# A change to a kernel

A Trainium2 kernel in raw Bass. Each change is traced through the code before it is run; then its result is given, and at the end why.

## The inputs

From the reference program:

~~~python
D_MODEL = 1024
BATCH = 1
SEQ = 1024
DEPTH = 1
CHUNK = 64
Q_BLOCK = 128
N_MIXERS = 3
SB_HEADS = 16
SB_HEAD_DIM = D_MODEL // SB_HEADS
CONV_WIDTH = 3
ML_HEADS = 8
ML_QK_DIM = D_MODEL // (2 * ML_HEADS)
ML_V_DIM = D_MODEL // ML_HEADS
ML_QK_WIDTH = ML_HEADS * ML_QK_DIM
ML_IN_WIDTH = 2 * ML_QK_WIDTH + 2 * D_MODEL + 2 * ML_HEADS
D_FF = ((8 * D_MODEL + 3 * 256 - 1) // (3 * 256)) * 256
N_SB = (DEPTH + 2) // N_MIXERS
N_GC = (DEPTH + 1) // N_MIXERS
N_ML = DEPTH // N_MIXERS
RMS_EPS = 1e-6
kernel_name = "hybrid_stickbreak_conv_mlstm_encoder"
_drawn_inputs = setup_inputs
def setup_inputs(seed: int = 0) -> dict:
    key = jax.random.key(seed)
    ks = jax.random.split(key, 20)
    f32 = jnp.float32
    def dense(k, shape):
        return jax.random.normal(k, shape, f32) * (shape[-2] ** -0.5)
    def gain(k):
        return 1.0 + 0.05 * jax.random.normal(k, (DEPTH, D_MODEL), f32)
    return {
        "x": jax.random.normal(ks[0], (BATCH, SEQ, D_MODEL), f32),
        "ln_mix_pre": gain(ks[1]),
        "ln_mix_post": gain(ks[2]),
        "ln_ffn_pre": gain(ks[3]),
        "ln_ffn_post": gain(ks[4]),
        "sb_w_qkv": dense(ks[5], (N_SB, D_MODEL, 3 * D_MODEL)),
        "sb_w_o": dense(ks[6], (N_SB, D_MODEL, D_MODEL)),
        "gc_w_in": dense(ks[7], (N_GC, D_MODEL, 3 * D_MODEL)),
        "gc_conv_w": jax.random.normal(ks[8], (N_GC, CONV_WIDTH, D_MODEL), f32) * (CONV_WIDTH ** -0.5),
        "gc_conv_b": 0.02 * jax.random.normal(ks[9], (N_GC, D_MODEL), f32),
        "gc_w_out": dense(ks[10], (N_GC, D_MODEL, D_MODEL)),
        "ml_w_in": dense(ks[11], (N_ML, D_MODEL, ML_IN_WIDTH)),
        "ml_b_i": 0.1 * jax.random.normal(ks[12], (N_ML, ML_HEADS), f32),
        "ml_b_f": 3.0 + 0.5 * jax.random.normal(ks[13], (N_ML, ML_HEADS), f32),
        "ml_w_out": dense(ks[14], (N_ML, D_MODEL, D_MODEL)),
        "ffn_w_gu": dense(ks[15], (DEPTH, D_MODEL, 2 * D_FF)),
        "ffn_w_down": dense(ks[16], (DEPTH, D_FF, D_MODEL)),
    }
def setup_inputs(seed=0):
    import zlib
    import numpy as np
    out = dict(_drawn_inputs(seed))
    spreads = {}
    factors = {}
    for name, (base, spread) in spreads.items():
        noise = np.random.default_rng([zlib.crc32(name.encode()), seed]).standard_normal(out[name].shape)
        drawn = base * np.exp(spread * noise) if base else spread * noise
        out[name] = __import__('jax').numpy.asarray(drawn.astype(out[name].dtype))
    for name, factor in factors.items():
        out[name] = (out[name] * factor).astype(out[name].dtype)
    return out
~~~

## The kernel

This version passes the check below. Parts that the changes do not touch are left out, as marked.

~~~python
from contextlib import ExitStack
import concourse.bass as bass
from concourse import mybir
F32 = mybir.dt.float32
F32R = mybir.dt.float32r
ALU = mybir.AluOpType
ACT = mybir.ActivationFunctionType
P = 128
D = 1024
SEQ = 1024
KT = D // P
NT = SEQ // P
HALF = 512
HD = 64
PAIRS = D // (2 * HD)
D_FF = ((8 * D + 3 * 256 - 1) // (3 * 256)) * 256
NF = D_FF // P
# ... lines 18 to 20 left out
UNITS1 = 4 * PAIRS
UNITS = UNITS1 + 3 * NF
SLOTS = 32
# ... lines 24 to 28 left out
CHUNKS = [(r, a, b, n == len(row_chunks(r)) - 1) for r in range(NT) for n, (a, b) in enumerate(row_chunks(r))]
NCH = len(CHUNKS)
# ... lines 31 to 55 left out
def acc_base(p):
    return 6 if isinstance(p, int) and p == 0 else 12 + 22 * (p - 1)
# ... lines 58 to 60 left out
UNIT_OFF = {"q": 0, "wo": 1, "k": 2, "v": 3}
def step_units(p, kind):
    if isinstance(p, int) and p == 0:
        n = {"q": 0, "k": 1, "v": 2}[kind]
        return 6 + 2 * n, 3 + n
    if isinstance(p, int) and p >= PAIRS - 1:
        return acc_base(PAIRS - 1) + 16 * (p - (PAIRS - 1)), unit_base(PAIRS - 1) + p - (PAIRS - 1)
    return acc_base(p) + ACC_OFF[kind], unit_base(p) + UNIT_OFF[kind]
def unit_slot(p, kind):
    if isinstance(p, int):
        return step_units(p, kind)[1] % 2
    return UNIT_OFF[kind] % 2
ACC_END = 12 + 22 * (PAIRS - 2) + 32
# ... lines 74 to 79 stand in the diff
        def sem(name):
            return ctx.enter_context(nc.semaphore(name))
        def alloc(stack, name, shape, dt=F32):
            return stack.enter_context(nc.sbuf_tensor(name, shape, dt))
        hnT_hi = alloc(ctx, "hnT_hi", [P, KT, SEQ], F32R)
        hnT_lo = alloc(ctx, "hnT_lo", [P, KT, SEQ], F32R)
        acc = alloc(ctx, "acc", [P, NT, D])
# ... lines 87 to 91 left out
        ss = alloc(ctx, "ss", [P, 4 * NT])
# ... lines 93 to 95 left out
        with ExitStack() as one:
# ... lines 97 to 110 left out
            with ExitStack() as tr:
# ... lines 112 to 115 left out
                junk_t = alloc(tr, "junk_t", [P, D])
        with ExitStack() as st:
            g_pre_s = alloc(st, "g_pre_s", [P, D])
            hn_s = alloc(st, "hn_s", [P, 2, D])
            junk_s = alloc(st, "junk_s", [P, D])
        with ExitStack() as two:
# ... lines 122 to 124 left out
            sg = alloc(two, "sg", [P, 2, HALF])
# ... lines 126 to 129 left out
        bank = [ctx.enter_context(nc.psum_tensor(f"bank{n}", [P, HALF], F32)) for n in range(8)]
        ACCB = bank[0:2]
        ZB = bank[2:4]
        TB = bank[4:6]
# ... lines 134 to 139 stand in the diff
        raw_in = [sem("raw_in0"), sem("raw_in1")]
        gain_in = sem("gain_in")
        gain2_in = sem("gain2_in")
        gain3_in = sem("gain3_in")
        x_again = [sem("x_again0"), sem("x_again1")]
# ... lines 145 to 147 left out
        w_ready = sem("w_ready")
        sq_done = sem("sq_done")
        ms_done = sem("ms_done")
        rstd_done = sem("rstd_done")
        hn_ready = sem("hn_ready")
# ... lines 153 to 156 left out
        t_lo = sem("t_lo")
        acc_full = sem("acc_full")
        acc_hi = sem("acc_hi")
        acc_free = sem("acc_free")
        z_full = sem("z_full")
# ... lines 162 to 168 left out
        o_lo = sem("o_lo")
        gate_full = sem("gate_full")
        up_full = sem("up_full")
        sg_ready = sem("sg_ready")
        silu_ready = sem("silu_ready")
        prod_ready = sem("prod_ready")
# ... lines 175 to 178 left out
        y_free = sem("y_free")
# ... lines 180 to 182 left out
        x_tiles = x.rearrange("b (t p) d -> p (b t) d", p=P)
# ... lines 184 to 205 left out
        def _(act):
            def split_hi(n, slot, raw_slot, count):
                act.wait_ge(raw_in[raw_slot], count)
                nc.scalar.activation(w_hi[slot], raw[:, raw_slot, :], ACT.Copy).then_inc(w_hi_ready, 1)
            def raw_count(n, parity):
                return 16 * (n // 2 + 1) if isinstance(n, int) else 8 * (n - parity) + 16
# ... lines 212 to 220 left out
            for t in range(NT):
                act.wait_ge(x_tile[t], 16)
                if t:
# ... lines 224 to 248 stand in the diff
                if isinstance(p, int) and p == 0:
                    if kind == "wo":
                        return
                    n = {"q": 4, "k": 5, "v": 6}[kind]
                    act.wait_ge(acc_full, before_count(p, kind))
# ... lines 254 to 258 left out
                else:
                    n = unit_base(p) + UNIT_OFF[kind] + 1
                    par = (UNIT_OFF[kind] + 1) % 2
                    act.wait_ge(acc_full, before_count(p, kind))
                    split_hi(n, par, par, raw_count(n, par))
            def o_copy(p, h, half_q, half):
                sb = 4 * p + 2 * h + half_q
                act.wait_ge(av_done, 2 * NCH * p + NCH * h + (NCH if half_q else 8))
                if not (isinstance(sb, int) and sb == 0 and half == 0):
                    act.wait_ge(o_lo, 2 * sb + half)
# ... lines 269 to 276 stand in the diff
                    if s in T_SLOT:
                        n, kind, h, j = T_SLOT[s]
                        g = t_index(p, n)
                        b = n % 2
                        if kind == "v" and not tail:
                            if not first:
                                act.wait_ge(av_done, 2 * NCH * p)
                            t_hi_copy(g, b, V[:, j:j + 4, :, 0, :],
                                      TB[b][:, :].rearrange("p (k h c) -> p k h c", k=4, h=2))
                        elif kind != "v" and not (kind == "prev" and first):
                            a = av_index(p, kind, h, j)
                            if not (isinstance(a, int) and a < 2):
                                act.wait_ge(av_done, a - 1)
                            w = P * (min(j, 3) + 1 if kind == "lo" else j - 3)
                            t_hi_copy(g, b, AT_hi[:, b, 0:w], TB[b][:, 0:w])
                    if s in Z_SLOT and not tail:
                        h, c = Z_SLOT[s]
                        r, a, e, _ = CHUNKS[c]
                        z = 2 * NCH * p + NCH * h + c
                        R = 16 * p + 8 * h + r
                        if (c == 0 or CHUNKS[c - 1][0] != r) and not (isinstance(R, int) and R < 2):
                            act.wait_ge(row_done, R - 1)
                        act.wait_ge(z_full, z + 1)
                        at = ROW_AT[r] + a - P * r
                        nc.scalar.activation(A[r // 4][:, at:at + e - a], ZB[c % 2][:, 0:e - a],
                                             ACT.Sigmoid, scale=Z_SCALE)
                        nc.scalar.activation(stay[r % 2][:, 1 + a - P * r:1 + e - P * r], ZB[c % 2][:, 0:e - a],
                                             ACT.Sigmoid, scale=-Z_SCALE).then_inc(sig_done, 1)
# ... lines 305 to 342 stand in the diff
                    act.wait_ge(x2_ready, k)
# ... lines 344 to 376 stand in the diff
                base = 6 * g - 2
                def split(off, s, count):
                    act.wait_ge(s, count)
                    n = UNITS1 + base + off
# ... lines 381 to 407 left out
        def _(pool):
# ... lines 409 to 419 left out
            def split_lo(n, slot, raw_slot):
                pool.wait_ge(w_hi_ready, n + 1)
                nc.gpsimd.tensor_tensor(w_lo[slot], raw[:, raw_slot, :], w_hi[slot].bitcast(F32),
                                        ALU.subtract).then_inc(w_ready, 1)
            def inverse_rms(col, count):
                nc.gpsimd.tensor_scalar(ms[:, col:col + 1], ss[:, col:col + 1], 1.0 / D, EPS,
                                        ALU.mult, ALU.add).then_inc(ms_done, 1)
                pool.wait_ge(ms_done, count + 1)
                nc.gpsimd.tensor_tensor(rstd[:, col:col + 1], ms[:, col:col + 1], mhalf[:, :],
                                        ALU.pow).then_inc(rstd_done, 1)
# ... lines 430 to 439 stand in the diff
                tail = slots < SLOTS
                for s in range(slots):
                    if s in Z_SLOT and not tail:
                        h, c = Z_SLOT[s]
                        r, a, _, _ = CHUNKS[c]
                        if a == P * r:
                            pool.wait_ge(sig_done, 2 * NCH * p + NCH * h + c + 1)
                            diag = A[r // 4][:, ROW_AT[r]:ROW_AT[r] + P]
                            nc.gpsimd.tensor_tensor(diag, diag, keep[:, :], ALU.mult)
                            diag = stay[r % 2][:, 1:1 + P]
                            nc.gpsimd.affine_select(out=diag, in_=diag, compare_op=ALU.is_gt, fill=1.0, base=0,
                                                    pattern=[[1, P]], channel_multiplier=-1).then_inc(mask_done, 1)
                    if s % 8 == 1 and not tail:
                        kind = FILL_KIND[s // 8]
                        if isinstance(p, int) and p == 0:
                            if kind != "wo":
                                n = {"q": 4, "k": 5, "v": 6}[kind]
                                split_lo(n, n % 2, n % 2)
                        elif isinstance(p, int) and p == PAIRS - 1:
                            if kind == "wo":
                                split_lo(31, 1, 1)
                        else:
                            q = (UNIT_OFF[kind] + 1) % 2
                            split_lo(unit_base(p) + UNIT_OFF[kind] + 1, q, q)
            step(0, 0, first=True)
            with pool.Fori(0, PAIRS // 2 - 1) as i:
# ... lines 466 to 477 stand in the diff
                    pool.wait_ge(x_again[t % 2], 16 * (t // 2 + 1))
                    nc.gpsimd.tensor_tensor(acc[:, t, :], acc[:, t, :], x_in[:, t % 2, :],
# ... lines 480 to 488 stand in the diff
            def h_lo_chunk(g, e, par, c):
                n = 4 * g + 2 * e + c
                pool.wait_ge(h_hi_ready, n + 1)
# ... lines 492 to 499 stand in the diff
            with pool.Fori(0, (NG - 1) // 2) as i:
                for u in range(2):
                    g, par, m_mod = 2 * i + 1 + u, (1 + u) % 2, (4 + 6 * u) % 3
                    base = UNITS1 + 6 * g - 2
# ... lines 504 to 523 left out
        def _(dve):
# ... lines 525 to 527 left out
            def norm_lo(index, t, half):
                ks, cols = slice(4 * half, 4 * half + 4), slice(t * P, (t + 1) * P)
# ... lines 530 to 532 left out
            for t in range(NT + 1):
                if t < NT:
                    dve.wait_ge(rstd_done, t + 1)
                    if t >= 2:
                        dve.wait_ge(t_full, 2 * (t - 1))
                    nc.vector.scalar_tensor_tensor(out=hn_s[:, t % 2, :], in0=acc[:, t, :],
                                                   scalar=rstd[:, t:t + 1], in1=g_pre_s[:, :],
                                                   op0=ALU.mult, op1=ALU.mult).then_inc(hn_ready, 1)
# ... lines 541 to 572 stand in the diff
                        b = n % 2
                        if kind == "v" and not tail:
                            t_lo_sub(g, V[:, j:j + 4, :, 1, :],
                                     TB[b][:, :].rearrange("p (k h c) -> p k h c", k=4, h=2),
                                     V[:, j:j + 4, :, 0, :])
# ... lines 578 to 598 stand in the diff
                        w = ROW_W[r]
                        st = stay[r % 2]
                        dve.wait_ge(mask_done, R + 1)
                        dve.wait_ge(sig_done, 2 * NCH * p + NCH * h + LAST_CHUNK[r] + 1)
                        nc.vector.tensor_tensor_scan(st[:, 1:1 + w], st[:, 1:1 + w], st[:, 1:1 + w], 1.0,
                                                     ALU.mult, ALU.bypass).then_inc(scan_done, 1)
# ... lines 605 to 607 left out
                    if s in O_SLOT and not (first and O_SLOT[s][0] < 0):
                        dp, h, half_q, half = O_SLOT[s]
                        rows = slice(HD * h, HD * (h + 1))
                        dve.wait_ge(o_half, 8 * (p + dp) + 4 * h + 2 * half_q + half + 1)
                        cols = slice(HALF * half_q + 256 * half, HALF * half_q + 256 * half + 256)
                        nc.vector.tensor_tensor(oT_hi[rows, cols], OB[half_q][0:HD, half * 256:half * 256 + 256],
                                                o_part[rows, :], ALU.add)
                        nc.vector.tensor_tensor(o_part[rows, :], OB[half_q][0:HD, half * 256:half * 256 + 256],
                                                o_part[rows, :], ALU.add).then_inc(o_sum, 1)
# ... lines 617 to 637 stand in the diff
                if 2 <= k <= NT + 1:
                    t = k - 2
                    dve.wait_ge(rstd_done, NT + 2 * t + 3 if t < NT - 1 else 3 * NT)
                    if t >= 2:
                        dve.wait_ge(t_full, T_TRANS + 2 * (t - 1))
                    nc.vector.scalar_tensor_tensor(out=hn_t[:, t % 2, :], in0=acc[:, t, :],
# ... lines 644 to 657 stand in the diff
                for c in range(2):
                    ffn_chunk(0, e, 0, c)
            dve.wait_ge(y_zero, 1)
            def y_add(g, k):
                n = 16 * g + k
                dve.wait_ge(y_full, n + 1)
                cols = slice((k % 2) * HALF, (k % 2 + 1) * HALF)
                nc.vector.tensor_tensor(y[:, k // 2, cols], YB[k % 4][:, :], y[:, k // 2, cols],
                                        ALU.add).then_inc(y_free, 1)
            with dve.Fori(0, (NG - 1) // 2) as i:
                for u in range(2):
                    g, par = 2 * i + 1 + u, (1 + u) % 2
# ... lines 670 to 678 left out
            def finish(t):
# ... lines 680 to 683 left out
                nc.vector.tensor_tensor(y[:, t, :], y[:, t, :], acc[:, t, :], ALU.add).then_inc(out_ready, 1)
            for t in range(NT + 1):
                if t < NT:
                    y_add(NG - 1, 2 * t)
                    y_add(NG - 1, 2 * t + 1)
                if t:
# ... lines 690 to 703 stand in the diff
                if n >= 2:
                    pe.wait_ge(t_lo, n - 1)
                for q in range(4):
                    k = 4 * half + q
# ... lines 708 to 734 stand in the diff
                    dp = 0
                    at = s - AV_LAG
                    if at < 0:
                        dp, at = -1, at + SLOTS
                    if at in T_SLOT and T_SLOT[at][1] != "v" and not (first and (dp < 0 or T_SLOT[at][1] == "prev")):
# ... lines 740 to 749 left out
                        pe.wait_ge(t_lo, t_index(p + dp, n) + 1)
                        v = V[:, j, h, :, :].rearrange("p a c -> p (a c)")
                        nc.tensor.matmul(OB[half_q][:, 0:w], v, AT_hi[:, b, 0:w], start=start, stop=False,
# ... lines 753 to 758 stand in the diff
                        b = n % 2
                        if kind == "v" and not tail:
                            pe.wait_ge(t_lo, g - 1)
                            if n == 4:
                                pe.wait_ge(acc_free, acc_base(p) if not first else 6)
                            for q in range(4):
                                mm = nc.tensor.transpose(TB[b][:, q * P:(q + 1) * P],
                                                         vT[:, (j + q) * P:(j + q + 1) * P], ident[:, :])
                            mm.then_inc(t_full, 1)
                        elif kind != "v" and not (kind == "prev" and first):
# ... lines 769 to 772 left out
                            for q, r in enumerate(rows):
                                at_ = ROW_AT[r] + (j - r) * P
                                mm = nc.tensor.transpose(TB[b][:, q * P:(q + 1) * P],
                                                         A[r // 4][:, at_:at_ + P], ident[:, :])
                            mm.then_inc(t_full, 1)
                    if s in Z_SLOT and not tail:
# ... lines 779 to 786 left out
                        qs, ks = slice(r * P, (r + 1) * P), slice(a, e)
                        dst = ZB[c % 2][:, 0:e - a]
                        nc.tensor.matmul(dst, q_hi[hr, par, qs], k_hi[hr, par, ks], start=True, stop=False)
                        nc.tensor.matmul(dst, q_hi[hr, par, qs], k_lo[hr, par, ks], start=False, stop=False)
# ... lines 791 to 855 stand in the diff
                        wh, wl = w_hi[slots[e]][:, cols], w_lo[slots[e]][:, cols]
                        nc.tensor.matmul(YB[k % 4][:, :], hh, wh, start=(e == 0), stop=False)
# ... lines 858 to 869 stand in the diff
                    base = UNITS1 + 6 * g - 2
# ... lines 871 to 877 stand in the diff
            m = 6 * (NG - 1) + 4
            down(NG - 1, (NG - 1) % 2, [m % 3, (m + 1) % 3], last=True)
def kernel(**inputs):
# ... lines 881 to 891 left out
    wo = [w_o[p * P:(p + 1) * P] for p in range(PAIRS)]
    gate = [col_units(w_gu, f) for f in range(NF)]
    up = [col_units(w_gu, NF + f) for f in range(NF)]
    down = [w_down[f * P:(f + 1) * P] for f in range(NF)]
# ... lines 896 to 917 left out
~~~

## The check

Each version is built for the chip and then run in the instruction-level simulator with its race detector on. The run must end, and the outputs must be finite and agree with the reference within bounds. A version can fail by a data race, a semaphore race, a deadlock, NaN or inf, wrong values, a read of memory that it has not written, or a refusal by the build. The simulator fills memory that was never written with NaN and refuses most reads of bytes that still belong to an earlier tile. The race detector takes semaphore waits and drains, with what follows from them, as order. Queue order serves between TensorE's matmuls and transposes, except in the row-tile case below; on another engine it does not order a compute instruction's write after an earlier compute instruction's read, whatever the distance. It also counts as data races, when nothing orders them, two engines on one PSUM bank and 32-partition quadrant, reads included; two matmuls from different row tiles of one tiling mode into one bank and quadrant; and two Pool instructions in which different Q7 cores both read or both write the same 16 partitions, the cores being counted from each operand's start partition. A wait on an engine's compute instruction covers its earlier compute instructions. Most reads of SBUF or PSUM bytes last written under another tensor's name are refused, padding included.

## Change 1, to the kernel above

~~~diff
--- before.py
+++ after.py
@@ -74,6 +74,10 @@
 T_TRANS = T_START - 4 + T_PER_STEP * PAIRS + 4
 T_END = T_TRANS + 2 * NT
 FILL_KIND = ["q", "wo", "k", "v"]
+O_SLOT = {2: (-1, 1, 0, 0), 3: (-1, 1, 0, 1), 6: (-1, 1, 1, 0), 7: (-1, 1, 1, 1),
+          18: (0, 0, 0, 0), 19: (0, 0, 0, 1), 25: (0, 0, 1, 0), 26: (0, 0, 1, 1)}
+FIRST_ACC = [("q", 0), ("k", 0), ("q", 1), ("k", 1), ("v", 0), ("v", 1)]
+NORM_LAG = 3
 def encoder_layer(nc, x, g_mix_pre, g_mix_post, g_ffn_pre, g_ffn_post, units, out):
     ctx = ExitStack()
     with ctx:
@@ -134,6 +138,7 @@
         OB = bank[6:8]
         GATEB, UPB = ZB, OB
         YB = ACCB + TB
+        FIRST_GATE_B = [ZB[0], ACCB[0], ZB[1], ACCB[1]]
         w_hi = [w_hi01[:, 0, :], w_hi01[:, 1, :], w_hi2[:, :]]
         w_lo = [w_lo01[:, 0, :], w_lo01[:, 1, :], w_lo2[:, :]]
         x_tile = [sem(f"x_tile{t}") for t in range(NT)]
@@ -224,25 +229,23 @@
                     act.wait_ge(sq_done, t)
                 nc.scalar.activation(junk_s[:, :], acc[:, t, :], ACT.Square,
                                      accum_out=ss[:, t:t + 1]).then_inc(sq_done, 1)
-                if t == 1:
+                if t == 3:
                     split_hi(0, 0, 0, 16)
+                if t == 6:
                     split_hi(1, 1, 1, 16)
                 if t >= 2:
                     start_hi(t - 2)
             start_hi(NT - 2)
             start_hi(NT - 1)
-            def qk_hi(index, kind, par, c):
+            def qk_hi(index, kind, par, c, b):
                 act.wait_ge(acc_full, index + 1)
                 dst = q_hi if kind == "q" else k_hi
-                nc.scalar.activation(dst[:, par, c * HALF:(c + 1) * HALF], ACCB[c][:, :],
+                nc.scalar.activation(dst[:, par, c * HALF:(c + 1) * HALF], ACCB[b][:, :],
                                      ACT.Copy).then_inc(acc_hi, 1)
-            for n, kind in enumerate("qkv"):
-                if n:
-                    act.wait_ge(acc_full, 2 * n)
-                    split_hi(n + 1, (n + 1) % 2, (n + 1) % 2, raw_count(n + 1, 0))
-                for c in range(2):
-                    if kind != "v":
-                        qk_hi(2 * n + c, kind, 0, c)
+            for n, (kind, c) in enumerate(FIRST_ACC[:4]):
+                qk_hi(n, kind, 0, c, n % 2)
+                if n >= 2:
+                    split_hi(n, n % 2, n % 2, raw_count(n, 0))
             def split_slot(p, s):
                 st = s // 8
                 kind = FILL_KIND[st]
@@ -269,8 +272,6 @@
                 rows = slice(HD * h, HD * (h + 1))
                 nc.scalar.activation(o_part[rows, :], OB[half_q][HD:P, half * 256:half * 256 + 256],
                                      ACT.Copy).then_inc(o_half, 1)
-            O_SLOT = {2: (-1, 1, 0, 0), 3: (-1, 1, 0, 1), 6: (-1, 1, 1, 0), 7: (-1, 1, 1, 1),
-                      18: (0, 0, 0, 0), 19: (0, 0, 0, 1), 25: (0, 0, 1, 0), 26: (0, 0, 1, 1)}
             def step(p, par, first=False, proj=True, wo=True, slots=SLOTS):
                 for s in range(slots):
                     tail = slots < SLOTS
@@ -305,38 +306,27 @@
                     if proj and s in (4, 8, 20, 24) and not tail:
                         kind = "q" if s < 16 else "k"
                         c = 0 if s % 8 == 4 else 1
-                        qk_hi(step_units(p, kind)[0] + c, kind, 1 - par, c)
+                        qk_hi(step_units(p, kind)[0] + c, kind, 1 - par, c, c)
                     if s in O_SLOT and not (first and O_SLOT[s][0] < 0):
                         dp, h, half_q, half = O_SLOT[s]
                         o_copy(p + dp, h, half_q, half)
                     if s % 8 == 1 and not tail:
                         split_slot(p, s)
+                    if tail and s >= 4:
+                        norm(s - 4)
             step(0, 0, first=True, wo=False)
             with act.Fori(0, PAIRS // 2 - 1) as i:
                 for u in range(2):
                     step(2 * i + 1 + u, (1 + u) % 2)
             step(PAIRS - 1, 1, proj=False)
-            act.wait_ge(z_full, 2 * NCH * PAIRS)
-            act.dma_start(g_post_t[:, :], g_mix_post.partition_broadcast(P)).then_inc(gain2_in, 16)
-            act.dma_start(g_ffn_t[:, :], g_ffn_pre.partition_broadcast(P)).then_inc(gain2_in, 16)
-            for t in range(2):
-                act.dma_start(x_in[:, t, :], x_tiles[:, t, :]).then_inc(x_again[t], 16)
-            step(PAIRS, 0, proj=False, slots=8)
             def split_at(m, waits):
                 for s, v in waits:
                     act.wait_ge(s, v)
                 split_hi(UNITS1 + m, m % 3, m % 2, 16 * ((UNITS1 + m) // 2 + 1))
-            def square(src, index):
-                if index != NT:
-                    act.wait_ge(sq_done, index)
-                nc.scalar.activation(junk_t[:, :], src, ACT.Square,
-                                     accum_out=ss[:, index:index + 1]).then_inc(sq_done, 1)
-            split_at(0, [(acc_full, ACC_END - 16)])
-            for k in range(NT + 3):
+            def norm(k):
                 if k < NT:
                     act.wait_ge(acc_free, ACC_END - 16 + 2 * (k + 1))
-                    nsq = NT + (2 * k - 1 if k else 0)
-                    act.wait_ge(sq_done, nsq)
+                    act.wait_ge(sq_done, NT + (2 * k - 1 if k else 0))
                     nc.scalar.activation(junk_t[:, :], acc[:, k, :], ACT.Square,
                                          accum_out=ss[:, NT + k:NT + k + 1]).then_inc(sq_done, 1)
                 if 1 <= k <= NT:
@@ -344,33 +334,44 @@
                     if k + 1 < NT:
                         act.dma_start(x_in[:, (k + 1) % 2, :], x_tiles[:, k + 1, :]
                                       ).then_inc(x_again[(k + 1) % 2], 16)
-                    nsq = NT + 2 * k if k < NT else 3 * NT - 1
-                    act.wait_ge(sq_done, nsq)
+                    act.wait_ge(sq_done, NT + 2 * k if k < NT else 3 * NT - 1)
                     nc.scalar.activation(junk_t[:, :], acc[:, k - 1, :], ACT.Square,
                                          accum_out=ss[:, 2 * NT + k - 1:2 * NT + k]).then_inc(sq_done, 1)
-                if k >= 3:
-                    t = k - 3
+                if k >= NORM_LAG:
+                    t = k - NORM_LAG
                     for half in range(2):
                         n = T_TRANS + 2 * t + half
                         t_hi_copy(n, n % 2, hnT_hi[:, 4 * half:4 * half + 4, t * P:(t + 1) * P],
                                   TB[n % 2][:, :].rearrange("p (k c) -> p k c", k=4))
+            act.wait_ge(z_full, 2 * NCH * PAIRS)
+            act.dma_start(g_post_t[:, :], g_mix_post.partition_broadcast(P)).then_inc(gain2_in, 16)
+            act.dma_start(g_ffn_t[:, :], g_ffn_pre.partition_broadcast(P)).then_inc(gain2_in, 16)
+            for t in range(2):
+                act.dma_start(x_in[:, t, :], x_tiles[:, t, :]).then_inc(x_again[t], 16)
+            step(PAIRS, 0, proj=False, slots=8)
+            for k in range(4, NT + NORM_LAG):
+                if k == 4:
+                    split_at(0, [(acc_full, ACC_END - 16)])
+                if k == NT:
+                    split_at(1, [(acc_full, ACC_END)])
+                if k == NT + 1:
+                    split_at(2, [])
+                norm(k)
             act.dma_start(g_out[:, :], g_ffn_post.partition_broadcast(P)).then_inc(gain3_in, 16)
             def ffn_chunk(g, e, par, c):
                 n = 4 * g + 2 * e + c
                 act.wait_ge(up_full, n + 1)
                 if not (isinstance(n, int) and n < 2):
                     act.wait_ge(h_ready, n - 1)
-                nc.scalar.activation(sg[:, c, :], GATEB[c][:, :], ACT.Sigmoid).then_inc(sg_ready, 1)
+                gate_b = FIRST_GATE_B[2 * e + c] if isinstance(g, int) and g == 0 else GATEB[c]
+                nc.scalar.activation(sg[:, c, :], gate_b[:, :], ACT.Sigmoid).then_inc(sg_ready, 1)
                 act.wait_ge(prod_ready, n + 1)
                 nc.scalar.activation(h_hi[:, par, e, c * HALF:(c + 1) * HALF], sg[:, c, :],
                                      ACT.Copy).then_inc(h_hi_ready, 1)
-            split_at(1, [(acc_full, ACC_END)])
-            split_at(2, [])
-            split_at(3, [(gate_full, 2)])
-            for c in range(2):
-                ffn_chunk(0, 0, 0, c)
+            ffn_chunk(0, 0, 0, 0)
+            split_at(3, [(gate_full, 3)])
+            ffn_chunk(0, 0, 0, 1)
             split_at(4, [(up_full, 2)])
-            split_at_5 = [(gate_full, 4)]
             for c in range(2):
                 ffn_chunk(0, 1, 0, c)
             def ffn_step(g, par, m_mod):
@@ -430,10 +431,9 @@
             for t in range(NT):
                 pool.wait_ge(sq_done, t + 1)
                 inverse_rms(t, t)
-                if t == 2:
+                if t == 4:
                     split_lo(0, 0, 0)
-                if t == 5:
-                    split_lo(1, 1, 1)
+            split_lo(1, 1, 1)
             split_lo(2, 0, 0)
             split_lo(3, 1, 1)
             def step(p, par, first=False, proj=True, slots=SLOTS):
@@ -466,12 +466,14 @@
                 for u in range(2):
                     step(2 * i + 1 + u, (1 + u) % 2)
             step(PAIRS - 1, 1, proj=False)
-            step(PAIRS, 0, slots=8)
-            split_lo(UNITS1, 0, 0)
-            for k in range(NT + 2):
+            for k in range(NT + 1):
                 if k < NT:
-                    pool.wait_ge(sq_done, NT + (2 * k if k else 0) + (1 if k == 0 else 0))
+                    pool.wait_ge(sq_done, NT + (2 * k if k else 1))
                     inverse_rms(NT + k, NT + (2 * k - 1 if k else 0))
+                if k == 4:
+                    split_lo(UNITS1, 0, 0)
+                if k == NT:
+                    split_lo(UNITS1 + 1, 1, 1)
                 if 1 <= k <= NT:
                     t = k - 1
                     pool.wait_ge(mix_scaled, t + 1)
@@ -480,9 +482,7 @@
                                             ALU.add).then_inc(x2_ready, 1)
                     pool.wait_ge(sq_done, NT + 2 * k + 1 if k < NT else 3 * NT)
                     inverse_rms(2 * NT + t, NT + 2 * k if k < NT else 3 * NT - 1)
-            split_lo(UNITS1 + 1, 1, 1)
             split_lo(UNITS1 + 2, 2, 0)
-            split_lo(UNITS1 + 3, 0, 1)
             pool.wait_ge(hn_ready, 2 * NT)
             pool.wait_ge(t_lo, T_END)
             nc.gpsimd.memset(y[:, :, :], 0.0).then_inc(y_zero, 1)
@@ -492,8 +492,9 @@
                 cols = slice(c * HALF, (c + 1) * HALF)
                 nc.gpsimd.tensor_tensor(h_lo[:, par, e, cols], sg[:, c, :], h_hi[:, par, e, cols].bitcast(F32),
                                         ALU.subtract).then_inc(h_ready, 1)
-            for c in range(2):
-                h_lo_chunk(0, 0, 0, c)
+            h_lo_chunk(0, 0, 0, 0)
+            split_lo(UNITS1 + 3, 0, 1)
+            h_lo_chunk(0, 0, 0, 1)
             split_lo(UNITS1 + 4, 1, 0)
             for c in range(2):
                 h_lo_chunk(0, 1, 0, c)
@@ -541,32 +542,48 @@
                 if t:
                     norm_lo(2 * t - 2, t - 1, 0)
                     norm_lo(2 * t - 1, t - 1, 1)
-            dve.wait_ge(hn_ready, NT)
-            for t in range(NT):
-                nc.vector.memset(acc[:, t, :], 0.0)
-            def qk_lo(index, hi_count, kind, par, c):
+            def qk_lo(hi_count, kind, par, c, b):
                 dve.wait_ge(acc_hi, hi_count)
                 hi, lo = (q_hi, q_lo) if kind == "q" else (k_hi, k_lo)
                 cols = slice(c * HALF, (c + 1) * HALF)
-                nc.vector.tensor_tensor(lo[:, par, cols], ACCB[c][:, :], hi[:, par, cols].bitcast(F32),
+                nc.vector.tensor_tensor(lo[:, par, cols], ACCB[b][:, :], hi[:, par, cols].bitcast(F32),
                                         ALU.subtract).then_inc(acc_free, 1)
             def v_copy(index, c):
                 dve.wait_ge(acc_full, index + 1)
                 nc.vector.tensor_copy(vT[:, c * HALF:(c + 1) * HALF], ACCB[c][:, :]).then_inc(acc_free, 1)
-            for n, kind in enumerate("qk"):
-                for c in range(2):
-                    qk_lo(2 * n + c, 2 * n + c + 1, kind, 0, c)
+            for n, (kind, c) in enumerate(FIRST_ACC[:4]):
+                qk_lo(n + 1, kind, 0, c, n % 2)
+            dve.wait_ge(hn_ready, NT)
+            for t in range(NT):
+                nc.vector.memset(acc[:, t, :], 0.0)
             v_copy(4, 0)
             def out_add(index, t, c):
                 dve.wait_ge(acc_full, index + 1)
                 cols = slice(c * HALF, (c + 1) * HALF)
                 nc.vector.tensor_tensor(acc[:, t, cols], ACCB[c][:, :], acc[:, t, cols],
                                         ALU.add).then_inc(acc_free, 1)
-            O_SLOT = {2: (-1, 1, 0, 0), 3: (-1, 1, 0, 1), 6: (-1, 1, 1, 0), 7: (-1, 1, 1, 1),
-                      18: (0, 0, 0, 0), 19: (0, 0, 0, 1), 25: (0, 0, 1, 0), 26: (0, 0, 1, 1)}
+            def projections(p, par, s, first, proj, tail):
+                if s == 0 and not tail:
+                    v_copy(acc_base(p) - 1 if not first else 5, 1)
+                if proj and s in (4, 8, 20, 24):
+                    kind = "q" if s < 16 else "k"
+                    c = 0 if s % 8 == 4 else 1
+                    qk_lo(4 * p + 4 + (0 if kind == "q" else 2) + c + 1, kind, 1 - par, c, c)
+                if proj and s == 28:
+                    v_copy(step_units(p, "v")[0], 0)
             def step(p, par, first=False, proj=True, wo=True, slots=SLOTS):
                 tail = slots < SLOTS
                 for s in range(slots):
+                    if s == 8:
+                        projections(p, par, s, first, proj and not tail, tail)
+                    if not tail and wo and 8 <= s <= 16:
+                        index = step_units(p, "wo")[0]
+                        if s == 8:
+                            dve.wait_ge(acc_free, index)
+                        if s > 8:
+                            out_add(index + 2 * (s - 9) + 1, s - 9, 1)
+                        if s < 16:
+                            out_add(index + 2 * (s - 8), s - 8, 0)
                     if s in T_SLOT:
                         n, kind, h, j = T_SLOT[s]
                         g = t_index(p, n)
@@ -578,21 +595,8 @@
                         elif kind != "v" and not (kind == "prev" and first):
                             w = P * (min(j, 3) + 1 if kind == "lo" else j - 3)
                             t_lo_sub(g, AT_lo[:, b, 0:w], TB[b][:, 0:w], AT_hi[:, b, 0:w])
-                    if s == 0 and not tail:
-                        v_copy(acc_base(p) - 1 if not first else 5, 1)
-                    if not tail and proj:
-                        if s in (4, 8, 20, 24):
-                            kind = "q" if s < 16 else "k"
-                            c = 0 if s % 8 == 4 else 1
-                            hi_count = 4 * p + 4 + (0 if kind == "q" else 2) + c + 1
-                            qk_lo(step_units(p, kind)[0] + c, hi_count, kind, 1 - par, c)
-                        if s == 28:
-                            v_copy(step_units(p, "v")[0], 0)
-                    if not tail and wo and 9 <= s <= 16:
-                        if s == 9:
-                            dve.wait_ge(acc_free, step_units(p, "wo")[0])
-                        for c in range(2):
-                            out_add(step_units(p, "wo")[0] + 2 * (s - 9) + c, s - 9, c)
+                    if s != 8:
+                        projections(p, par, s, first, proj and not tail, tail)
                     if s in ROW_SLOT and not tail:
                         h, r = ROW_SLOT[s]
                         R = 16 * p + 8 * h + r
@@ -617,21 +621,23 @@
                         dve.wait_ge(o_sum, 8 * (p + dp) + 4 * h + 2 * half_q + half + 1)
                         nc.vector.tensor_tensor(oT_lo[rows, cols], o_part[rows, :], oT_hi[rows, cols].bitcast(F32),
                                                 ALU.subtract).then_inc(o_lo, 1)
+                    if tail and s >= 4:
+                        norm(s - 4)
             step(0, 0, first=True, wo=False)
             with dve.Fori(0, PAIRS // 2 - 1) as i:
                 for u in range(2):
                     step(2 * i + 1 + u, (1 + u) % 2)
             step(PAIRS - 1, 1, proj=False)
-            step(PAIRS, 0, proj=False, wo=False, slots=8)
-            dve.wait_ge(gain2_in, 32)
-            dve.wait_ge(acc_free, ACC_END - 16)
-            for k in range(NT + 4):
+            def norm(k):
+                if k == 0:
+                    dve.wait_ge(gain2_in, 32)
+                    dve.wait_ge(acc_free, ACC_END - 16)
                 if k < NT:
                     for c in range(2):
                         out_add(ACC_END - 16 + 2 * k + c, k, c)
                 if 1 <= k <= NT:
                     t = k - 1
-                    dve.wait_ge(rstd_done, NT + (2 * t if t else 0) + (1 if t == 0 else 0))
+                    dve.wait_ge(rstd_done, NT + (2 * t if t else 1))
                     nc.vector.scalar_tensor_tensor(out=acc[:, t, :], in0=acc[:, t, :],
                                                    scalar=rstd[:, NT + t:NT + t + 1], in1=g_post_t[:, :],
                                                    op0=ALU.mult, op1=ALU.mult).then_inc(mix_scaled, 1)
@@ -644,14 +650,18 @@
                                                    scalar=rstd[:, 2 * NT + t:2 * NT + t + 1],
                                                    in1=g_ffn_t[:, :], op0=ALU.mult,
                                                    op1=ALU.mult).then_inc(hn_ready, 1)
-                if 3 <= k <= NT + 2:
-                    t = k - 3
+                if NORM_LAG <= k:
+                    t = k - NORM_LAG
                     for half in range(2):
                         norm_lo(T_TRANS + 2 * t + half, t, half)
+            step(PAIRS, 0, proj=False, wo=False, slots=8)
+            for k in range(4, NT + NORM_LAG):
+                norm(k)
             def ffn_chunk(g, e, par, c):
                 n = 4 * g + 2 * e + c
                 dve.wait_ge(sg_ready, n + 1)
-                nc.vector.tensor_tensor(sg[:, c, :], GATEB[c][:, :], sg[:, c, :], ALU.mult).then_inc(silu_ready, 1)
+                gate_b = FIRST_GATE_B[2 * e + c] if isinstance(g, int) and g == 0 else GATEB[c]
+                nc.vector.tensor_tensor(sg[:, c, :], gate_b[:, :], sg[:, c, :], ALU.mult).then_inc(silu_ready, 1)
                 dve.wait_ge(silu_ready, n + 1)
                 nc.vector.tensor_tensor(sg[:, c, :], UPB[c][:, :], sg[:, c, :], ALU.mult).then_inc(prod_ready, 1)
             for e in range(2):
@@ -690,14 +700,14 @@
                     finish(t - 1)
         @block.tensor
         def _(pe):
-            def project_tiles(c, slot, kts, index):
+            def project_tiles(c, slot, kts, b):
                 for kt in kts:
                     wh = w_hi[slot][:, kt * P:(kt + 1) * P]
                     wl = w_lo[slot][:, kt * P:(kt + 1) * P]
                     cols = slice(c * HALF, (c + 1) * HALF)
-                    nc.tensor.matmul(ACCB[c][:, :], wh, hnT_hi[:, kt, cols], start=(kt == 0), stop=False)
-                    nc.tensor.matmul(ACCB[c][:, :], wh, hnT_lo[:, kt, cols], start=False, stop=False)
-                    mm = nc.tensor.matmul(ACCB[c][:, :], wl, hnT_hi[:, kt, cols], start=False, stop=(kt == KT - 1))
+                    nc.tensor.matmul(ACCB[b][:, :], wh, hnT_hi[:, kt, cols], start=(kt == 0), stop=False)
+                    nc.tensor.matmul(ACCB[b][:, :], wh, hnT_lo[:, kt, cols], start=False, stop=False)
+                    mm = nc.tensor.matmul(ACCB[b][:, :], wl, hnT_hi[:, kt, cols], start=False, stop=(kt == KT - 1))
                 if kts[-1] == KT - 1:
                     mm.then_inc(acc_full, 1)
             def transpose_norm(n, src, half):
@@ -708,27 +718,55 @@
                     mm = nc.tensor.transpose(TB[n % 2][:, q * P:(q + 1) * P], src[:, k * P:(k + 1) * P], ident[:, :])
                 mm.then_inc(t_full, 1)
             pe.wait_ge(consts, 7)
-            for t in range(NT):
-                pe.wait_ge(hn_ready, t + 1)
-                for half in range(2):
-                    transpose_norm(2 * t + half, hn_s[:, t % 2, :], half)
-            for n in range(3):
-                pe.wait_ge(w_ready, n + 1)
-                for c in range(2):
-                    if n == 0:
-                        pe.wait_ge(t_lo, NT * (c + 1))
-                    if n:
-                        pe.wait_ge(acc_free, 2 * n + c - 1)
-                    project_tiles(c, n % 2, range(KT), 2 * n + c)
-            def out_project(index, t, slot):
-                for c in range(2):
-                    pe.wait_ge(acc_free, index + c - 1)
-                    cols = slice(c * HALF, (c + 1) * HALF)
-                    oh, ol = oT_hi[:, t * P:(t + 1) * P], oT_lo[:, t * P:(t + 1) * P]
-                    nc.tensor.matmul(ACCB[c][:, :], oh, w_hi[slot][:, cols], start=True, stop=False)
-                    nc.tensor.matmul(ACCB[c][:, :], oh, w_lo[slot][:, cols], start=False, stop=False)
-                    nc.tensor.matmul(ACCB[c][:, :], ol, w_hi[slot][:, cols], start=False, stop=True
-                                     ).then_inc(acc_full, 1)
+            for t in range(NT + 1):
+                if t < NT:
+                    pe.wait_ge(hn_ready, t + 1)
+                    for half in range(2):
+                        transpose_norm(2 * t + half, hn_s[:, t % 2, :], half)
+                for n in {4: [0], 6: [1], NT: [2, 3, 4, 5]}.get(t, []):
+                    kind, c = FIRST_ACC[n]
+                    unit = "qkv".index(kind)
+                    pe.wait_ge(w_ready, unit + 1)
+                    pe.wait_ge(t_lo, NT * (c + 1))
+                    if n >= 2:
+                        pe.wait_ge(acc_free, n - 1)
+                    project_tiles(c, unit % 2, range(KT), n % 2)
+            def out_project(index, t, c, slot):
+                pe.wait_ge(acc_free, index + c - 1)
+                cols = slice(c * HALF, (c + 1) * HALF)
+                oh, ol = oT_hi[:, t * P:(t + 1) * P], oT_lo[:, t * P:(t + 1) * P]
+                nc.tensor.matmul(ACCB[c][:, :], oh, w_hi[slot][:, cols], start=True, stop=False)
+                nc.tensor.matmul(ACCB[c][:, :], oh, w_lo[slot][:, cols], start=False, stop=False)
+                nc.tensor.matmul(ACCB[c][:, :], ol, w_hi[slot][:, cols], start=False, stop=True
+                                 ).then_inc(acc_full, 1)
+            def out_last(k, c):
+                if k == 0 and c == 0:
+                    pe.wait_ge(w_ready, UNITS1)
+                    pe.wait_ge(o_lo, 8 * PAIRS - 2)
+                if k == 4 and c == 0:
+                    pe.wait_ge(o_lo, 8 * PAIRS)
+                out_project(ACC_END - 16 + 2 * k, k, c, 1)
+            def fill(p, s, part, proj, wo):
+                kind = FILL_KIND[s // 8]
+                if kind == "wo":
+                    if wo:
+                        index, n = step_units(p, "wo")
+                        if s == 8 and part == 0:
+                            pe.wait_ge(w_ready, n + 1)
+                            pe.wait_ge(o_lo, 8 * p - 2)
+                        if s == 12 and part == 0:
+                            pe.wait_ge(o_lo, 8 * p)
+                        out_project(index + 2 * (s - 8), s - 8, part, unit_slot(p, "wo"))
+                elif proj:
+                    index, n = step_units(p, kind)
+                    c = (s % 8) // 4
+                    if part == 0:
+                        if s % 8 == 0:
+                            pe.wait_ge(w_ready, n + 1)
+                        if s % 4 == 0:
+                            pe.wait_ge(acc_free, index + c - 1)
+                    k0 = 2 * (s % 4) + part
+                    project_tiles(c, unit_slot(p, kind), range(k0, k0 + 1), c)
             def step(p, par, first=False, proj=True, wo=True, slots=SLOTS):
                 tail = slots < SLOTS
                 for s in range(slots):
@@ -753,6 +791,10 @@
                                          skip_group_check=True)
                         nc.tensor.matmul(OB[half_q][:, 0:w], v, AT_lo[:, b, 0:w], start=False, stop=stop,
                                          skip_group_check=True).then_inc(av_done, 1)
+                    if not tail:
+                        fill(p, s, 0, proj, wo)
+                    elif s >= 4:
+                        out_last(s - 4, 0)
                     if s in T_SLOT:
                         n, kind, h, j = T_SLOT[s]
                         g = t_index(p, n)
@@ -791,65 +833,56 @@
                         nc.tensor.matmul(dst, q_lo[hr, par, qs], k_hi[hr, par, ks], start=False, stop=True
                                          ).then_inc(z_full, 1)
                     if not tail:
-                        kind = FILL_KIND[s // 8]
-                        if kind == "wo":
-                            if wo:
-                                index, n = step_units(p, "wo")
-                                if s == 8:
-                                    pe.wait_ge(w_ready, n + 1)
-                                    pe.wait_ge(o_lo, 8 * p - 2)
-                                if s == 12:
-                                    pe.wait_ge(o_lo, 8 * p)
-                                out_project(index + 2 * (s - 8), s - 8, unit_slot(p, "wo"))
-                        elif proj:
-                            index, n = step_units(p, kind)
-                            c = (s % 8) // 4
-                            if s % 8 == 0:
-                                pe.wait_ge(w_ready, n + 1)
-                            if s % 4 == 0:
-                                pe.wait_ge(acc_free, index + c - 1)
-                            k0 = 2 * (s % 4)
-                            project_tiles(c, unit_slot(p, kind), range(k0, k0 + 2), index + c)
+                        fill(p, s, 1, proj, wo)
+                    elif s >= 4:
+                        out_last(s - 4, 1)
+                        if s == 7:
+                            pe.wait_ge(hn_ready, NT + 1)
+                            for half in range(2):
+                                transpose_norm(T_TRANS + half, hn_t[:, 0, :], half)
             step(0, 0, first=True, wo=False)
             with pe.Fori(0, PAIRS // 2 - 1) as i:
                 for u in range(2):
                     step(2 * i + 1 + u, (1 + u) % 2)
             step(PAIRS - 1, 1, proj=False)
             step(PAIRS, 0, proj=False, wo=False, slots=8)
-            pe.wait_ge(w_ready, UNITS1)
-            for k in range(NT + 3):
-                if k < NT:
-                    if k == 0:
-                        pe.wait_ge(o_lo, 8 * PAIRS - 2)
-                    if k == 4:
-                        pe.wait_ge(o_lo, 8 * PAIRS)
-                    out_project(ACC_END - 16 + 2 * k, k, 1)
-                if k >= 3:
-                    t = k - 3
-                    pe.wait_ge(hn_ready, NT + t + 1)
-                    for half in range(2):
-                        transpose_norm(T_TRANS + 2 * t + half, hn_t[:, t % 2, :], half)
-            def gate_up(g, e, c, is_up, slot):
-                dst = (UPB if is_up else GATEB)[c][:, :]
+            def gate_up(is_up, c, slot, bank_ap):
                 cols = slice(c * HALF, (c + 1) * HALF)
-                n = 4 * g + 2 * e + c
-                if not is_up and not (isinstance(n, int) and n < 2):
-                    pe.wait_ge(prod_ready, n - 1)
                 for kt in range(KT):
                     wh = w_hi[slot][:, kt * P:(kt + 1) * P]
                     wl = w_lo[slot][:, kt * P:(kt + 1) * P]
-                    nc.tensor.matmul(dst, wh, hnT_hi[:, kt, cols], start=(kt == 0), stop=False)
-                    nc.tensor.matmul(dst, wh, hnT_lo[:, kt, cols], start=False, stop=False)
-                    mm = nc.tensor.matmul(dst, wl, hnT_hi[:, kt, cols], start=False, stop=(kt == KT - 1))
+                    nc.tensor.matmul(bank_ap, wh, hnT_hi[:, kt, cols], start=(kt == 0), stop=False)
+                    nc.tensor.matmul(bank_ap, wh, hnT_lo[:, kt, cols], start=False, stop=False)
+                    mm = nc.tensor.matmul(bank_ap, wl, hnT_hi[:, kt, cols], start=False, stop=(kt == KT - 1))
                 mm.then_inc(up_full if is_up else gate_full, 1)
-            def down(g, par, slots, last=None):
+            def gate_up_first(m, c):
+                pe.wait_ge(w_ready, UNITS1 + m + 1)
+                if m % 2 == 0:
+                    dst = FIRST_GATE_B[m + c]
+                else:
+                    dst = UPB[c]
+                    if m == 3:
+                        pe.wait_ge(prod_ready, c + 1)
+                gate_up(m % 2 == 1, c, m % 3, dst[:, :])
+            for k in range(4, NT + NORM_LAG):
+                if k < NT:
+                    for c in range(2):
+                        out_last(k, c)
+                if k == NT - 1:
+                    pe.wait_ge(t_lo, T_TRANS + NT)
+                if NT - 1 <= k < NT + 2:
+                    gate_up_first(k - (NT - 1), 0)
+                t = k - NORM_LAG
+                pe.wait_ge(hn_ready, NT + t + 1)
+                for half in range(2):
+                    transpose_norm(T_TRANS + 2 * t + half, hn_t[:, t % 2, :], half)
+            def down(g, par, slots, last=False):
                 pe.wait_ge(h_ready, 4 * g + 4)
                 for k in range(16):
                     t, c = k // 2, k % 2
                     cols = slice(c * HALF, (c + 1) * HALF)
-                    n = 16 * g + k
                     if k >= 4 or last:
-                        pe.wait_ge(y_free, n - 3)
+                        pe.wait_ge(y_free, 16 * g + k - 3)
                     for e in range(2):
                         hh = h_hi[:, par, e, t * P:(t + 1) * P]
                         hl = h_lo[:, par, e, t * P:(t + 1) * P]
@@ -858,12 +891,9 @@
                         nc.tensor.matmul(YB[k % 4][:, :], hh, wl, start=False, stop=False)
                         mm = nc.tensor.matmul(YB[k % 4][:, :], hl, wh, start=False, stop=(e == 1))
                     mm.then_inc(y_full, 1)
-            for m in range(4):
-                pe.wait_ge(w_ready, UNITS1 + m + 1)
-                for c in range(2):
-                    if m == 0:
-                        pe.wait_ge(t_lo, T_TRANS + NT * (c + 1))
-                    gate_up(0, m // 2, c, m % 2 == 1, m % 3)
+            pe.wait_ge(t_lo, T_END)
+            for m, c in ((0, 1), (1, 1), (2, 1), (3, 0), (3, 1)):
+                gate_up_first(m, c)
             with pe.Fori(0, (NG - 1) // 2) as i:
                 for u in range(2):
                     g, par, m_mod = 2 * i + 1 + u, (1 + u) % 2, (4 + 6 * u) % 3
@@ -871,7 +901,10 @@
                     for m in range(4):
                         pe.wait_ge(w_ready, base + m + 1)
                         for c in range(2):
-                            gate_up(g, m // 2, c, m % 2 == 1, (m_mod + m) % 3)
+                            n = 4 * g + 2 * (m // 2) + c
+                            if m % 2 == 0:
+                                pe.wait_ge(prod_ready, n - 1)
+                            gate_up(m % 2 == 1, c, (m_mod + m) % 3, (UPB if m % 2 else GATEB)[c][:, :])
                     pe.wait_ge(w_ready, base + 6)
                     down(g - 1, 1 - par, [(m_mod + 4) % 3, (m_mod + 5) % 3])
             pe.wait_ge(w_ready, UNITS)
~~~

### Trace

1. Hunks in order.
- Constants: `O_SLOT` becomes global; `FIRST_ACC`, `NORM_LAG` = 3 and `FIRST_GATE_B` = [ZB0, ACC0, ZB1, ACC1] are new.
- ACT: units 0 and 1 split later; `qk_hi` takes a bank; `norm(k)` runs inside the tail step; splits 0, 1, 2 sit inside the norm loop; split 3 moves between FFN chunks.
- Pool: split order changes, and the empty tail step goes.
- DVE: the acc memset moves after the first `qk_lo`; slot 8 and the `out_add` calls are reordered; `norm` moves into the tail.
- PE: first projections are interleaved with the transposes; `fill` is halved around the transposes; `out_last`, `gate_up_first` and `down` change.

2. First projections: can PE stick at t=4? It needs `w_ready` 1 and `t_lo` 8. ACT splits unit 0 at t=3, Pool at t=4. DVE iteration 4 finishes `norm_lo` 6 and 7 (t_lo 8). At t=6, PE needs `w_ready` 2, which Pool gives after all eight rms values. That takes ACT's square 7, preceded by split 1 and `start_hi(4)`, whose transposes PE issued at t=4. No cycle.

3. Banks and slots there. n=0..5 use banks 0,1,0,1,0,1. For n=2, `pe.wait_ge(acc_free, n - 1)` is 1: bank 0 was read. For n=4 it is 3, for n=5 it is 4. Unit 2 overwrites slot 0 on ACT after acc_full 3, when q halves n=0 and n=2 are done; unit 3 overwrites slot 1 after acc_full 4. Raw counts are 32 and 32. `v_copy(4, 0)` reads ACC0 and `v_copy(5, 1)` ACC1, the banks written. The q/k bytes may lie over the `st` buffers, but ACT first passes `start_hi(7)`, hence all transposes of `hn_s`.

4. Memset of acc after `qk_lo`: it keeps `hn_ready` NT. Later adds wait `acc_free` at slot 8, which covers `v_copy` issued after the memset. Ordered.

5. Slot 8 on DVE: does `qk_lo` before the transpose subtraction make a cycle? It needs ACT's slot 8 `qk_hi`, which follows ACT's T and Z work. PE reaches T(8) after part 0, which needs acc_free index-1 (q half 0, DVE slot 4) and o_lo 8p-2 (slot 3). T(8) needs earlier `t_lo`. ACT's Z could want `row_done`, but the old code also placed slot 8's `qk_lo` before the row scan, so no new edge appears. PE part 1 then waits acc_free index, given by this `qk_lo`. The inner waits of Z on PE are left out.

6. Slot 9: DVE adds index+1, then index+2. PE part 0 waits acc_free index+1, given at DVE slot 8, and fills index+2. Part 1 waits index+2, given by the first add of slot 9. At slot 15 PE ends index+15, added at DVE slot 16. k at slot 16 waits index+15, satisfied by slot 15's adds; its second half waits one more at slot 20. The first q half waits acc_base-1 at slot 0 and acc_base at slot 4; `v_copy` at slot 0 supplies the latter. With `proj` false in step 7, slot 8 still sees acc_base after `v_copy`.

7. Tail step. `out_last(0,0)` at s=4 wants o_lo 62; slots 2 and 3 of pair 7 bring 8*7+6 = 62. At k=4 it wants 64, given at s=7. Columns read at k<4 lie below 512; DVE writes columns from 512 at s=6,7. DVE `norm(0)` adds at s=4; ACT waits acc_free +2. ACT `norm(1)` needs x2_ready 1, from DVE `norm(1)` through Pool. Pool's rstd order is 9, 10, 11, 12, 13; DVE t=0 wants 11, t=6 wants 23, t=7 wants 24. ACT's sq_done at k=8 is 8+1+14 = 23 = 3*NT-1. All agree.

8. `norm(3)` at s=7: ACT copies TB after PE's transposes at the end of s=7, which want hn_ready NT+1 from DVE `norm(2)`. DVE issues its k=3 adds and its scaling before `norm_lo`. No ring. At k=4, hn_t slot 0 is rewritten after t_full T_TRANS+2.

9. k=7..9 on PE. `t_lo` T_TRANS+8 means t=0..3, finished by DVE `norm(6)` with PE transposes at k=6. Gate (0,0) needs unit 32: ACT and Pool split it at k=4, after acc_full ACC_END-16, so slot 0 is free. Gate (1,0) at k=8 needs unit 33, split by ACT after acc_full ACC_END and by Pool before its mix_scaled wait. At k=9 unit 34 needs Pool to end k=8, which needs ACT and DVE `norm(8)`, supplied by PE k=8 transposes. DVE `norm(8)` wants t_full of t=4, issued at k=7. No ring.

10. FFN first group. gate_full order is (0,0), (2,0), (0,1), so `split_at(3, [(gate_full, 3)])` frees slot 0 after both uses of unit 32. up_full 2 covers (1,0) and (1,1), freeing slot 1 for unit 36. Chunks see ZB0, ACC0, ZB1, ACC1, each written before the matching up_full on PE. ACC banks are free by `pe.wait_ge(t_lo, T_END)`. UPB0 is OB0; o_lo 64 covers its readers. (3,c) waits prod_ready c+1. PE's (3,0) needs w_ready 36, which needs chunk 0 only: up_full 1, already issued.

11. Group 1: ZB0 waits prod_ready 3, ZB1 waits 4 and chunk 2 (ZB1) is product 3. `down(0)` writes ACC0 after h_ready 4, past all readers. The unit 37 split lines are left out; gate_full 4 is (2,1), the last gate reader of slot 2, so a wait for 4 holds.

12. Reused SBUF bytes. sg is now written after up_full 1, which no longer implies T_END; yet ACT has passed t_full for every norm transpose, so hn_t, g_ffn_t and x_in have been read. `w_hi2` is written by ACT at k=9, while hn_t and g_ffn_t still serve t=6,7. Where `w_hi2` stands against `hn_t` is in left-out lines. Likewise junk_t and hn_t are now written during the tail; the DMAs into their sibling buffers were already issued before the tail under z_full, which suggests that this region lies over q and k alone. Nothing printed shows an overlap.

13. Operands: all matmuls keep their shapes, banks hold 512 fp32, and Pool touches no PSUM. Same-engine acc updates are separated by rstd or acc_free waits.

14. Weighing: counters, slots and banks close. The riskiest new access is ACT's early write of `w_hi2` at k=9 (a race if it lies over hn_t), which no printed line settles; the riskiest printed one is the gate in ACC0, closed by `pe.wait_ge(t_lo, T_END)`. The forecast is a pass, with a data race as the remaining risk.

Verdict before the run: it passes the check (chance of passing: 75 in 100).

### Result

The version passed the check.

## Why change 1 passed

A near version deadlocked:

~~~text
DeadlockException: Deadlock detected!
simulate(): machine quiescent with 13 timeline(s) still parked — deadlock:
  Core 0: DVE waits for an instruction of its own.
  The program has branches, so an instruction said to be still to come may never run.
  Core 0: DVE is stuck at I-2849 (RegisterAlu, just before kernel.py:563): acc_free (Sem130) is 13 and must be >= 14. DVE I-2757 (TensorCopy, kernel.py:553) adds 1 on each pass of its loop, and DVE is stuck in that loop at I-2849; 76 more instructions would add to it.
[cut]
~~~

From that version to this one:

~~~diff
--- before.py
+++ after.py
@@ -563,7 +563,18 @@
                 nc.vector.tensor_tensor(acc[:, t, cols], ACCB[c][:, :], acc[:, t, cols],
                                         ALU.add).then_inc(acc_free, 1)
+            def projections(p, par, s, first, proj, tail):
+                if s == 0 and not tail:
+                    v_copy(acc_base(p) - 1 if not first else 5, 1)
+                if proj and s in (4, 8, 20, 24):
+                    kind = "q" if s < 16 else "k"
+                    c = 0 if s % 8 == 4 else 1
+                    qk_lo(4 * p + 4 + (0 if kind == "q" else 2) + c + 1, kind, 1 - par, c, c)
+                if proj and s == 28:
+                    v_copy(step_units(p, "v")[0], 0)
             def step(p, par, first=False, proj=True, wo=True, slots=SLOTS):
                 tail = slots < SLOTS
                 for s in range(slots):
+                    if s == 8:
+                        projections(p, par, s, first, proj and not tail, tail)
                     if not tail and wo and 8 <= s <= 16:
                         index = step_units(p, "wo")[0]
@@ -585,14 +596,6 @@
                             w = P * (min(j, 3) + 1 if kind == "lo" else j - 3)
                             t_lo_sub(g, AT_lo[:, b, 0:w], TB[b][:, 0:w], AT_hi[:, b, 0:w])
-                    if s == 0 and not tail:
-                        v_copy(acc_base(p) - 1 if not first else 5, 1)
-                    if not tail and proj:
-                        if s in (4, 8, 20, 24):
-                            kind = "q" if s < 16 else "k"
-                            c = 0 if s % 8 == 4 else 1
-                            hi_count = 4 * p + 4 + (0 if kind == "q" else 2) + c + 1
-                            qk_lo(hi_count, kind, 1 - par, c, c)
-                        if s == 28:
-                            v_copy(step_units(p, "v")[0], 0)
+                    if s != 8:
+                        projections(p, par, s, first, proj and not tail, tail)
                     if s in ROW_SLOT and not tail:
                         h, r = ROW_SLOT[s]
~~~

The easiest place to break was DVE slot 8, where `dve.wait_ge(acc_free, index)` now stands a slot earlier than before, at the head of the `out_add` sequence.

Take p=1. PE's first output projection follows the two q halves, so index is `acc_base(1)` + 2 = 14. On DVE, `acc_free` is 11 after the first step. `v_copy` at slot 0 makes 12, `qk_lo` at slot 4 makes 13, and `qk_lo` at slot 8 makes 14. That last increment comes from the same engine, so it must be issued before the wait.

The near version called `qk_lo` below the wait in slot 8. Its message gives exactly this: "acc_free (Sem130) is 13 and must be >= 14" and "DVE waits for an instruction of its own". The example adder it names is a TensorCopy, likely `v_copy`. The missing increment at this point, by the code, is slot 8's `qk_lo`.

In the passing version `if s == 8:` calls `projections` first, and `if s != 8:` stops a second call. With `proj` false, index equals `acc_base(7)`, which slot 0's `v_copy` already supplies. The deciding rule comes from code and message: an engine cannot pass a wait whose increment stands later in its own stream.

On a chip. No chip run of this version is shown, and a pass in the simulator leaves that open.

The trace in hindsight. The forecast was right. Steps 5 and 6 come nearest. Step 5 rules out a ring through ACT and PE and notes that PE's index wait is "given by this `qk_lo`". Neither step tests DVE's own wait for index against that `qk_lo` when `proj` is true, which is the real risk; step 6 counts it only for `proj` false.

Step 10 is false in "needs chunk 0 only": `w_ready` 36 also needs `split_at(3, [(gate_full, 3)])`. That count is met by gate (0,1), which PE issues before (3,0), so the conclusion stands. Step 6 misnames one wait: the wait for `acc_base` at slot 4 belongs to the second q half, not the first, and its count is right.

Step 5's inner PE waits and step 11's unit 37 split rested on left-out lines. The pass settles for this checker that step 12's early writes, of `w_hi2` and of the tail's buffers, do not race; it does not show where those buffers lie.

To carry over. When a semaphore wait is moved earlier on an engine, count which increments come from that same engine and check that each one needed is issued above the wait, in the loop's middle steps as well as the special ones.
